# A change to a kernel

A Trainium2 kernel in raw Bass. Each change is traced through the code before it is run; then its result is given, and at the end why.

## The inputs

From the reference program:

~~~python
D_MODEL = 2048
BATCH = 1
SEQ = 256
DEPTH = 2
W_CONV = D_MODEL // 2
HEAD_DIM = 64
N_Q_HEADS = (D_MODEL // 2) // HEAD_DIM
N_KV_HEADS = N_Q_HEADS // 4
GQA_GROUP = N_Q_HEADS // N_KV_HEADS
W_ATT = N_Q_HEADS * HEAD_DIM
W_KV = N_KV_HEADS * HEAD_DIM
W_MIX = W_CONV + W_ATT
IN_SPLITS = [W_CONV, W_CONV, W_CONV, W_ATT, W_KV, W_KV, W_ATT]
W_IN = sum(IN_SPLITS)
CONV_WIDTH = 31
CONV_PAD = CONV_WIDTH // 2
WINDOW = 128
BLK = 128
NUM_BUCKETS = 32
MAX_DISTANCE = 128
PLE_DIM = 256
EPS = 1e-6
NEG = -1e30
DEPTH_2 = 1
D_MIX = D_MODEL
RWKV_HEAD = 64
RWKV_WIDTH = D_MIX // 2
RWKV_HEADS = RWKV_WIDTH // RWKV_HEAD
DECAY_LORA = 64
AAA_LORA = 64
GATE_LORA = 160
GN_EPS = 64e-5
QK_NOPE = 128
QK_ROPE = 64
V_HEAD = 128
MLA_WIDTH = D_MIX - RWKV_WIDTH
MLA_HEADS = MLA_WIDTH // V_HEAD
Q_LORA = 512
KV_LORA = 512
ROPE_THETA = 10000.0
Q_BLOCK = 128
D_FF = 5632
CONV_W = 3
NORM_EPS = 1e-6
NEG_INF = -1e30
D_IN = sum(IN_SPLITS_2)
_drawn_inputs = setup_inputs
def setup_inputs(seed=0):
    out = dict(first_inputs(seed))
    for name, value in second_inputs(seed + 1).items():
        if name != "x":
            out[name + "_2"] = value
    return out
def setup_inputs(seed=0):
    import zlib
    import numpy as np
    out = dict(_drawn_inputs(seed))
    spreads = {}
    factors = {'norm_g': 4.811,
     'conv_b': 3.686,
     'cln_g': 6.134,
     'cln_b': 7.198,
     'sink': 8.0,
     'pe_g': 3.612,
     'rwkv_w2_2': 32.399,
     'rwkv_k_k_2': 15.575,
     'rwkv_gn_w_2': 11.149,
     'rwkv_gn_b_2': 31.183,
     'mla_q_norm_g_2': 8.0,
     'mla_kv_norm_g_2': 5.586,
     'ffn_conv_b_2': 19.193,
     'rwkv_k_a_2': 3.38,
     'ffn_norm_g_2': 5.172}
    for name, (base, spread) in spreads.items():
        noise = np.random.default_rng([zlib.crc32(name.encode()), seed]).standard_normal(out[name].shape)
        drawn = base * np.exp(spread * noise) if base else spread * noise
        out[name] = jnp.asarray(drawn.astype(out[name].dtype))
    for name, factor in factors.items():
        out[name] = (out[name] * factor).astype(out[name].dtype)
    return out
~~~

## The kernel

This version passes the check below. Parts that the changes do not touch are left out, as marked.

~~~python
import numpy as np
from contextlib import ExitStack
import concourse.bass as bass
from concourse import mybir
F32 = mybir.dt.float32
F32R = mybir.dt.float32r
I32 = mybir.dt.int32
ALU = mybir.AluOpType
ACT = mybir.ActivationFunctionType
AX = mybir.AxisListType
P = 128
D = 2048
T = 256
KB = D // P
DEPTH = 2
HEADS, KV_HEADS, DH = 16, 4, 64
TAPS, PAD = 31, 15
BUCKETS, MAX_DIST, WINDOW = 32, 128, 128
CB = 1024 // P
# ... lines 20 to 29 left out
CH = 32
# ... lines 31 to 60 left out
class Sig:
    def __init__(self, ctx, nc, name):
        self.sem = ctx.enter_context(nc.semaphore(name))
# ... lines 64 to 68 left out
    def ahead(self, n):
        now = Sig.__new__(Sig)
        now.sem, now.base = self.sem, self.base
        self.base += n
        return now
# ... lines 74 to 106 left out
def program(nc, xT, pT, weights, params, sinks, rel_bias, lora, positions, consts, onehot, band_mask, masks, inv_freq, table, chunk_mats, out):
    ctx = ExitStack()
    with ctx:
# ... lines 110 to 136 left out
        t2 = place("t2", [P, T + 8])
        t3 = place("t3", [P, T + 8])
# ... lines 139 to 146 left out
        ps = ctx.enter_context(nc.psum_tensor("ps", [P, 8, 512], F32))
# ... lines 148 to 154 left out
        hi_done, lo_done, mm_done, ev_done = sig("hi_done"), sig("lo_done"), sig("mm_done"), sig("ev_done")
# ... lines 156 to 167 left out
        def sp_unit(sp, u0, j, i=0):
            sp.wait_ge(mm_done.sem, 4 * i + (u0 + j + 1))
            load_unit(sp, u0 + j + RING, None if isinstance(i, int) and i == 0 else 4 * i + (u0 + j + RING))
        def act_split(act, u0, j, i=0):
            v = u0 + j + LEAD
            act.wait_ge(raw_in[v % RING].sem, 16 * i + 16 * (v // RING + 1))
            act.activation(whi[:, v % RING, :], raw[:, v % RING, :], ACT.Copy).then_inc(hi_done.sem, 1)
        def dve_split(v_, u0, j, i=0, width=UNIT):
# ... lines 176 to 179 left out
        def pool_split(pool, u0, j, i=0):
# ... lines 181 to 189 left out
        cross_read = sig("cross_read")
# ... lines 191 to 200 left out
        def act_cross(act, u0, j, i, b, read):
            act.wait_ge(mm_done.sem, 4 * i + (u0 + j + 1))
            act.activation(crossed[:, b, :], ps[:, b, T:2 * T], ACT.Copy).then_inc(read.sem, 1)
        def pe_unit(pe, u0, j, i, op, kb=KB, k0=0, start=True, stop=True, bank=None, need=1, ready=None, wide=False, order=None):
            u = u0 + j
            pe.wait_ge(lo_done.sem, 4 * i + (u + 1))
            if need == 1 or start:
                pe.wait_ge(ev_done.sem, 4 * i + (u + 2 - need))
            b = u % 2 if bank is None else bank
            for n, k in enumerate(order or range(kb)):
                if ready is not None:
                    pe.wait_ge(*ready(k0 + k + 1))
                if wide:
                    mm = both_halves(pe, u, b, k * P, op, k0 + k, start and n == 0, stop and n == kb - 1)
                else:
                    mm = products(pe, u, ps[:, b, 0:T], k * P, op, k0 + k, start and n == 0, stop and n == kb - 1)
            mm.then_inc(mm_done.sem, 1)
        def units(eng, u0, n, body, chain=None, per=0, head=0):
# ... lines 219 to 266 left out
        def squares_pe(pe, src, stat):
            for c in range(KB):
                if c % 4 == 0:
                    pe.wait_ge(*sq_in(c // 4 + 1))
                mm = pe.matmul(ps[:, 7, 0:T], ones[:, :], src[:, c, :], start=c == 0, stop=c == KB - 1)
            mm.then_inc(stat[0].sem, 1)
        x_lo = sig("x_lo")
        def prologue():
            block = Stage()
            @block.sync
            def _(sp):
# ... lines 278 to 282 left out
                for dst, src in ((ones[:, :], consts[1, :, :]), (ident[:, :], consts[0, :, :]), (head_ones[:, :], consts[2, :, :]),
                                 (sink_b[:, :], sinks.to_broadcast([P, DEPTH * HEADS])),
                                 (rb[:, :], rel_bias), (oh[:, :], onehot), (bm[:, :], band_mask.to_broadcast([HEADS, 512]))):
                    sp.dma_start(dst, src).then_inc(loaded.sem, 16)
# ... lines 287 to 289 left out
            def _(act):
                def high(q):
                    act.wait_ge(*x_in[q](16))
                    for k in range(4 * q, 4 * q + 4):
                        act.activation(opnd[1][:, k, 0:T], hT[:, k, :], ACT.Copy, scale=par_of("norm_g", 0)[:, k:k + 1]).then_inc(hi_new.sem, 1)
                def split(v):
                    act.wait_ge(raw_in[v].sem, 16)
                    act.activation(whi[:, v, :], raw[:, v, :], ACT.Copy).then_inc(hi_done.sem, 1)
# ... lines 298 to 307 left out
            def _(v):
                v.memset(small[:, 0:1], 0.0).then_inc(ev_done.sem, 2)
# ... lines 310 to 331 left out
        def stat_here():
            return [x.ahead(1) for x in (stat_mm, stat_ms, stat_rt, rs_done)]
# ... lines 334 to 344 left out
        SLOTS = [("val", 0), ("glu", 0), ("v", 0), ("v", 1), ("k", 0), ("k", 1), ("val", 1), ("glu", 1)]
        for g in range(6):
            SLOTS += [("q", g), ("bz", g), ("val", g + 2), ("glu", g + 2)]
        SLOTS += [("q", 6), ("bz", 6), ("q", 7), ("bz", 7)] + [("az", c) for c in range(CB)]
        GATED = [m for m, (kind, n) in enumerate(SLOTS) if kind in ("glu", "bz", "az")]
        PAIRS = HEADS // 2
        taps_in_part = (8, 8, 8, 7)
        a_in = place("a_in", [P, T + 2 * PAD], at=arena)
        q_s = place("q_s", [P, 2, T], at=arena + 576)
        k_s = place("k_s", [P, 2, T], at=arena + 1088)
        v_s = place("v_s", [P, 2, T], at=arena + 1600)
        tok_s = place("tok_s", [P, 2, 2, T], at=arena + 1088)
        y_sq = place("y_sq", [P, 4, T], at=arena + 1088)
        bias_t = place("bias_t", [P, 2, 2, BAND], at=arena + 2112)
        flip_eye = place("flip_eye", [P, P], at=arena + 3648)
        y_ln = place("y_ln", [P, CB, T], at=arena + 4096)
        az = place("az", [P, CB, T], at=arena + 6144)
        bz_s = place("bz_s", [P, 3, T], at=arena + 8192)
        sm = place("sm", [P, 4, T + 1], at=arena + 8960)
        v_tok = place("v_tok", [P, 2, KV_HEADS * DH], at=arena + 9992)
        p_hl = place("p_hl", [P, PE_KB, 2 * T], F32R, at=arena + 10504)
        p_in = place("p_in", [P, PE_KB, T], at=arena + 11528)
        o_norm = place("o_norm", [P, 2, P], at=arena + 12040)
        att_probsT = [place(f"probsT{x}", [P, 8, P], at=area + x * KB * 2 * T) for x in range(2)]
        att_keysT = [place(f"keysT{x}", [P, KV_HEADS, T], at=area + x * KB * 2 * T + 8 * P) for x in range(2)]
        fr_counts = {"flip_in": 16, "p_in": 16, "p_hi": 1, "p_lo": 1, "gate": 24, "gated": 24, "conv": 1,
                     "tok": 1, "tok_read": 1, "turned": 1, "v_read": 1, "k_read": 1,
                     "sink": 8, "scores": 8, "biased": 8, "top": 8, "neg": 8, "exps": 8, "probsT": 8, "probsT_read": 8,
                     "out": 8, "normed": 8, "outT": 8, "mixed": 8, "hi": 8, "lo": 8,
                     "mean": 1, "centred": 1, "y_sq": 2, "var_mm": 2, "var": 1, "dev": 1, "inv": 1, "scaled": 1,
                     "affine": 8, "th": 8, "once": 8, "w": 8, "w_hi": 8, "w_lo": 8,
                     "e_even": 8, "e_odd": 6, "even_read": 8, "odd_read": 8}
        fr_sigs = {n: sig("fr_" + n) for n in fr_counts}
        ml, wi, ch, no = {}, {}, {}, {}
        def reuse_front_semaphores():
            over = iter(fr_sigs.values())
            for signals, names in ((ml, ("scores", "biased", "exps", "normed", "probsT", "probsT_read", "outT", "stored")),
                                   (wi, ("tok", "tok_read", "sc", "masked", "G", "G_read", "aq", "aq_read", "ry", "ry_read", "mn", "mn_read", "ends", "held")),
                                   (ch, ("state", "next", "y", "y_read")),
                                   (no, ("lora", "centred", "sq", "var", "ln", "rstd", "g", "gated", "hi", "mla"))):
                for n in names:
                    signals[n] = next(over).ahead(0)
        bias_ins = [sig(f"bias_in{x}") for x in range(2)]
        def phase_front(l, u0, op, nxt, ready=None, summed=None):
            conv_w = par_of("conv_w", l).rearrange("p (c k) -> p c k", k=TAPS + 1)
            g, b = par_of("cln_g", l), par_of("cln_b", l)
            sink = sink_b[:, l * HEADS:(l + 1) * HEADS]
            probsT, keysT = att_probsT[l % 2], att_keysT[l % 2]
            stat = stat_here()
# ... lines 394 to 399 stand in the diff
            def operand_ready(n):
                return fr["w_lo"](n) if n <= CB else fr["lo"](n - CB)
            stage.written = operand_ready
            @stage.sync
            def _(sp):
                def bias(h):
                    if h >= 2:
                        sp.wait_ge(*fr["biased"](h - 1))
                    row = table[2 * h:2 * h + 2, 0, :]
                    hankel = bass.AP(tensor=row.tensor, offset=row.offset + 1, ap=[[1, P], [512 * P, 2], [1, BAND]])
                    sp.dma_start(bias_t[:, h % 2, :, :], hankel).then_inc(bias_in[h % 2].sem, 16)
                if l == 0:
                    sp.wait_ge(*table_sb(1))
                    sp.dma_start(table[:, 0, :], tb[:, :]).then_inc(table_out.sem, 16)
                    sp.wait_ge(*table_out(16))
                else:
                    sp.wait_ge(*ready(KB))
                sp.dma_start(flip_eye[:, :], consts[3, :, :]).then_inc(fr["flip_in"].sem, 16)
                sp.dma_start(p_in[:, :, :], pT[l, :, :, :].rearrange("k p t -> p k t")).then_inc(fr["p_in"].sem, 16)
                bias(0)
                bias(1)
                for m in range(46):
                    sp_unit(sp, u0, m)
                    h = (m - 4) // 4
                    if m % 4 == 0 and 2 <= h < PAIRS:
                        bias(h)
            @stage.scalar
            def _(act):
                def gate(m):
                    kind, n = SLOTS[m]
                    src = {"glu": t1[:, 0:T], "bz": bz_s[:, n % 3, :], "az": az[:, n % CB, :]}[kind]
                    x = GATED.index(m)
                    act.wait_ge(ev_done.sem, u0 + m + 3)
                    if x:
                        act.wait_ge(*fr["gated"](x))
                    act.activation(ps[:, 6, 0:T], src, ACT.Tanh, scale=0.5).then_inc(fr["gate"].sem, 1)
                def put_sink(h):
                    dst = sm[:, :, T:T + 1].rearrange("p (e q) o -> p e (q o)", e=2)
                    act.activation(dst, spread(sink[:, 2 * h:2 * h + 2], 2, 2), ACT.Copy).then_inc(fr["sink"].sem, 1)
                def exps(h):
                    s = st[:, h % 3, :]
                    act.wait_ge(*fr["top"](h + 1))
                    act.activation(s[:, 4:8], s[:, 0:4], ACT.Copy, scale=-1.0).then_inc(fr["neg"].sem, 1)
                    act.wait_ge(*fr["neg"](h + 1))
                    for x in range(4):
                        ins = act.activation(sm[:, x, :], sm[:, x, :], ACT.Exp, bias=s[:, 4 + x:5 + x], accum_out=s[:, 12 + x:13 + x])
                    ins.then_inc(fr["exps"].sem, 1)
                    if h + 1 < PAIRS:
                        act.wait_ge(*fr["exps"](h + 1))
                        put_sink(h + 1)
                def probs(h):
# ... lines 451 to 453 left out
                    act.activation(probsT[:, :, :], ps[:, 2:4, :], ACT.Copy).then_inc(fr["probsT_read"].sem, 1)
                def high(h):
                    if l == 0 and h == 0:
                        act.wait_ge(*table_out(16))
                    act.wait_ge(*fr["mixed"](h + 1))
                    act.activation(nxt[:, CB + h, 0:T], ps[:, 7, 0:T], ACT.Copy).then_inc(fr["hi"].sem, 1)
                def affine(f):
                    y = ps[:, fin_bank[f % 2], 0:T]
                    if f == 0:
                        act.wait_ge(*fr["scaled"](1))
                    if f >= 2:
                        act.wait_ge(*fr["w_lo"](f - 1))
                    act.activation(y, y_ln[:, f, :], ACT.Identity, scale=g[:, f:f + 1], bias=b[:, f:f + 1]).then_inc(fr["affine"].sem, 1)
                    act.wait_ge(*fr["affine"](f + 1))
                    act.activation(th[f % 2][:, 0:T], y, ACT.Tanh, scale=0.5).then_inc(fr["th"].sem, 1)
                def conv_high(f):
                    if f == 0:
                        act.wait_ge(*fr["out"](PAIRS))
                    act.wait_ge(*fr["w"](f + 1))
                    act.activation(nxt[:, f, 0:T], ps[:, fin_bank[f % 2], T:2 * T], ACT.Copy).then_inc(fr["w_hi"].sem, 1)
                def even(n):
                    act.wait_ge(*fr["e_even"](n // 2 + 1))
                    act.activation(e_raw[:, n, :], ps[:, 2, 0:T], ACT.Copy, scale=0.5).then_inc(fr["even_read"].sem, 1)
                for m in range(46):
                    act_split(act, u0, m)
                    if m == 0:
                        stat_act(act, stat)
                    if m == 3:
                        act.wait_ge(*fr["p_in"](16))
                        act.activation(p_hl[:, :, 0:T], p_in[:, :, :], ACT.Copy).then_inc(fr["p_hi"].sem, 1)
                    if m == 7:
                        act.wait_ge(*fr["tok"](1))
                        act.activation(tok_s[:, :, :, :], ps[:, 2:4, :], ACT.Copy).then_inc(fr["tok_read"].sem, 1)
                        act.wait_ge(*fr["tok_read"](1))
                    if m == 8:
                        act.wait_ge(*fr["turned"](1))
                        act.activation(v_tok[:, :, :], ps[:, 4, :], ACT.Copy).then_inc(fr["v_read"].sem, 1)
                        act.activation(keysT[:, :, :], ps[:, 2:4, :], ACT.Copy).then_inc(fr["k_read"].sem, 1)
                        put_sink(0)
                    h, x = (m - 9) // 4, (m - 9) % 4
                    if x == 2 and 0 <= h < PAIRS:
                        exps(h)
                    if x == 0 and 1 <= h <= PAIRS:
                        probs(h - 1)
                    if x == 0 and 2 <= h <= PAIRS + 1:
                        high(h - 2)
                    if m == 38:
                        act.wait_ge(*fr["centred"](1))
                        act.activation(y_sq[:, :, :], y_ln[:, 0:4, :], ACT.Square).then_inc(fr["y_sq"].sem, 1)
                    if m == 39:
                        act.wait_ge(*fr["var_mm"](1))
                        act.activation(y_sq[:, :, :], y_ln[:, 4:8, :], ACT.Square).then_inc(fr["y_sq"].sem, 1)
# ... lines 506 to 511 stand in the diff
                        act.wait_ge(*fr["var"](1))
                        act.activation(t2[:, 0:T], t2[:, 0:T], ACT.Sqrt).then_inc(fr["dev"].sem, 1)
                    if m == 44:
                        even(0)
                        even(2)
                    if 41 <= m < 45:
                        affine(2 * (m - 41))
                        affine(2 * (m - 41) + 1)
                    if m == 44:
                        even(4)
                        even(6)
                    if m == 45:
                        for n in range(8, 16, 2):
                            even(n)
                        act.wait_ge(*fr["even_read"](8))
                        act.wait_ge(*fr["odd_read"](8))
                        act.activation(small[:, 5:6], small[:, 5:6], ACT.Copy).then_inc(ev_done.sem, 2)
            @stage.vector
            def _(v):
                link = dve_chain.start(v)
                if l == 0:
                    v.wait_ge(*table_sb(1))
                    v.memset(small[:, 5:6], 0.0)
                link(v.memset(a_in[:, 0:PAD], 0.0))
                link(v.memset(a_in[:, PAD + T:2 * PAD + T], 0.0))
                stat_dve(v, stat)
# ... lines 538 to 544 stand in the diff
                        dst = {"glu": t1[:, 0:T], "v": v_s[:, n % 2, :], "k": k_s[:, n % 2, :], "q": q_s[:, n % 2, :], "bz": bz_s[:, n % 3, :],
                               "az": az[:, n, :]}[kind]
                        ins = v.tensor_tensor(dst, src, rs[:, :], ALU.mult)
                    ins.then_inc(ev_done.sem, 1)
                def gated(m):
                    kind, n = SLOTS[m]
                    x = GATED.index(m)
                    v.wait_ge(*fr["gate"](x + 1))
                    dst, src = {"glu": (a_in[:, PAD:PAD + T], t0[:, 0:T]), "bz": (bz_s[:, n % 3, :], bz_s[:, n % 3, :]), "az": (az[:, n, :], az[:, n, :])}[kind]
                    v.scalar_tensor_tensor(dst, ps[:, 6, 0:T], 1.0, src, ALU.add, ALU.mult).then_inc(fr["gated"].sem, 1)
                    if kind == "glu":
                        v.wait_ge(*fr["gated"](x + 1))
                def conv(part, cc):
                    y = ps[:, 5, 0:T]
                    k0 = sum(taps_in_part[:part])
                    for k in range(k0, k0 + taps_in_part[part]):
                        taps, w = a_in[:, k:k + T], conv_w[:, cc, k:k + 1]
                        if k == 0:
                            link(v.tensor_scalar(y, taps, w, conv_w[:, cc, TAPS:TAPS + 1], ALU.mult, ALU.add))
                        elif k < TAPS - 1:
                            link(v.scalar_tensor_tensor(y, taps, w, y, ALU.mult, ALU.add))
                        else:
                            ins = v.scalar_tensor_tensor(y_ln[:, cc, :], taps, w, y, ALU.mult, ALU.add)
                            if cc == CB - 1:
                                ins.then_inc(fr["conv"].sem, 1)
                                v.wait_ge(*fr["conv"](1))
                            else:
                                link(ins)
                def biased(h):
                    s = st[:, h % 3, :]
                    v.wait_ge(*fr["scores"](h + 1))
                    v.wait_ge(*bias_in[h % 2](16 * (h // 2 + 1)))
                    v.wait_ge(*fr["sink"](h + 1))
                    if h:
                        v.wait_ge(*fr["probsT"](h))
                    for e in range(2):
                        rows = bias_t[:, h % 2, e, 0:T]
                        dims = [list(d) for d in rows.ap]
                        both = bass.AP(tensor=rows.tensor, offset=rows.offset, ap=[dims[0], [P, 2], [1, T]])
                        ins = v.scalar_tensor_tensor(sm[:, 2 * e:2 * e + 2, 0:T], ps[:, 2 + e, :].rearrange("p (q t) -> p q t", q=2), DH ** -0.5, both,
                                                     ALU.mult, ALU.add)
                    ins.then_inc(fr["biased"].sem, 1)
                    v.wait_ge(*fr["biased"](h + 1))
                    v.tensor_reduce(s[:, 0:4], sm[:, :, :], axis=AX.X, op=ALU.max).then_inc(fr["top"].sem, 1)
                def normed(h):
                    s = st[:, h % 3, :]
                    v.wait_ge(*fr["exps"](h + 1))
                    link(v.reciprocal(s[:, 24:28], s[:, 12:16]))
                    v.wait_ge(*fr["out"](h + 1))
# ... lines 594 to 617 left out
                def odd(n):
                    if n % 8 == 7:
                        v.wait_ge(mm_done.sem, u0 + 44 + n // 8 + 1)
# ... lines 621 to 623 left out
                for m in range(44):
# ... lines 625 to 648 left out
                    if m == 39:
                        v.wait_ge(*fr["var_mm"](2))
                        v.tensor_scalar(t2[:, 0:T], ps[:, 5, T:2 * T], 1.0 / (CB * P), EPS, ALU.mult, ALU.add).then_inc(fr["var"].sem, 1)
                    if m == 40:
                        v.wait_ge(*fr["dev"](1))
                        v.reciprocal(ps[:, 5, 0:T], t2[:, 0:T]).then_inc(fr["inv"].sem, 1)
# ... lines 655 to 677 left out
                conv_low(7)
                low_part(PAIRS - 1)
                odd(13)
                odd(15)
                dve_split(v, u0, 45)
                link.end()
            @stage.gpsimd
            def _(pool):
                pool.wait_ge(lo_done.sem, u0 + LEAD)
                units(pool, u0, 44, lambda j, i, m: pool_split(pool, u0, j, i))
            @stage.tensor
            def _(pe):
                def scores(h):
                    pe.wait_ge(ev_done.sem, u0 + SLOTS.index(("q", h)) + 3)
                    if h == 0:
                        pe.wait_ge(*fr["k_read"](1))
                    for e in range(2):
                        r = slice(DH * e, DH * e + DH)
                        for qb in range(2):
                            mm = pe.matmul(ps[:, 2 + e, qb * T:qb * T + T], q_s[r, h % 2, qb * P:qb * P + P], keysT[r, h // 2, :], start=True, stop=True)
                    mm.then_inc(fr["scores"].sem, 1)
                def transposes(h):
                    pe.wait_ge(*fr["exps"](h + 1))
                    for x in range(4):
                        for kb in range(2):
                            y = 2 * x + kb
                            mm = pe.transpose(ps[:, 2 + y // 4, (y % 4) * P:(y % 4) * P + P], sm[:, x, kb * P:kb * P + P], ident[:, :])
                    mm.then_inc(fr["probsT"].sem, 1)
                def values(h):
                    pe.wait_ge(*fr["probsT_read"](h + 1))
                    if h == 0:
                        pe.wait_ge(*fr["v_read"](1))
                    else:
                        pe.wait_ge(*fr["mixed"](h))
                    for x in range(4):
                        for kb in range(2):
                            mm = pe.matmul(ps[:, 4, x * DH:x * DH + DH], probsT[:, 2 * x + kb, :], v_tok[:, kb, DH * (h // 2):DH * (h // 2) + DH],
                                           start=kb == 0, stop=kb == 1)
                    mm.then_inc(fr["out"].sem, 1)
                def out_turned(h):
                    pe.wait_ge(*fr["normed"](h + 1))
                    for qb in range(2):
                        mm = pe.transpose(ps[:, 4, T + qb * P:T + qb * P + P], o_norm[:, qb, :], ident[:, :])
                    mm.then_inc(fr["outT"].sem, 1)
                def variance(x):
                    pe.wait_ge(*fr["y_sq"](x + 1))
                    for c in range(4):
                        mm = pe.matmul(ps[:, 5, T:2 * T], ones[:, :], y_sq[:, c, :], start=x == 0 and c == 0, stop=x == 1 and c == 3)
                    mm.then_inc(fr["var_mm"].sem, 1)
# ... lines 727 to 733 stand in the diff
                        pe.wait_ge(*summed(KB))
                        stat_pe(pe, stat)
                    if m == 6:
                        pe.wait_ge(ev_done.sem, u0 + 5 + 3)
                        for x, src in enumerate((v_s, k_s)):
                            for c in range(2):
                                for t in range(2):
                                    mm = pe.transpose(ps[:, 2 + x, t * T + c * P:t * T + c * P + P], src[:, c, t * P:t * P + P], ident[:, :])
                        mm.then_inc(fr["tok"].sem, 1)
                    if m == 7:
                        pe.wait_ge(*fr["tok_read"](1))
                        pe.wait_ge(*fr["flip_in"](16))
                        for t in range(2):
                            pe.matmul(ps[:, 4, t * T:t * T + T], flip_eye[:, :], tok_s[:, 0, 1 - t, :], start=True, stop=True)
                        for j in range(KV_HEADS):
                            for t in range(2):
                                keys = tok_s[:, 1, 1 - t, DH * j:DH * j + DH]
                                for e in range(2):
                                    dst = ps[DH * e:DH * e + DH, 2 + j // 2, (j % 2) * T + t * P:(j % 2) * T + t * P + P]
                                    mm = pe.matmul(dst, keys, flip_eye[:, :], start=True, stop=True)
                        mm.then_inc(fr["turned"].sem, 1)
                    h, x = (m - 9) // 4, (m - 9) % 4
                    if x == 0 and 1 <= h <= PAIRS:
                        values(h - 1)
                    if x == 0 and 0 <= h < PAIRS:
                        scores(h)
                    if x == 3 and 0 <= h < PAIRS:
                        transposes(h)
                    if x == 2 and 1 <= h <= PAIRS:
                        out_turned(h - 1)
                    if m == 36:
                        pe.wait_ge(*fr["conv"](1))
                        for c in range(CB):
                            mm = pe.matmul(ps[:, 5, 0:T], ones[:, :], y_ln[:, c, :], start=c == 0, stop=c == CB - 1)
                        mm.then_inc(fr["mean"].sem, 1)
                    if m in (38, 39):
                        variance(m - 38)
                pe.wait_ge(*fr["p_lo"](1))
                for n in range(KB):
                    u = u0 + 44 + n // 8
                    if n % 8 == 0:
                        pe.wait_ge(lo_done.sem, u + 1)
                    if n == 1:
                        pe.wait_ge(ev_done.sem, u0 + 43 + 3)
                    if n >= 2:
                        pe.wait_ge(*fr[("even_read", "odd_read")[n % 2]](n // 2))
                    for k in range(PE_KB):
                        mm = products(pe, u, ps[:, (2, 1)[n % 2], 0:T], (n % 8 * PE_KB + k) * P, p_hl, k, k == 0, k == PE_KB - 1)
                    if n % 8 == 7:
                        mm.then_inc(mm_done.sem, 1)
# ... lines 784 to 793 left out
        def residual_step(v, link, c, add, nxt, gain, new, written, summed):
            if summed is not None:
                v.wait_ge(summed.sem, summed.base + c)
            v.tensor_tensor(t3[:, 0:T], hT[:, c, :], add, ALU.add).then_inc(new.sem, 1)
            v.wait_ge(new.sem, new.base + c + 1)
            if nxt is not None and gain is not None:
                link(v.tensor_scalar(nxt[:, c, 0:T], t3[:, 0:T], gain[:, c, :], None, ALU.mult))
                v.scalar_tensor_tensor(nxt[:, c, T:2 * T], t3[:, 0:T], gain[:, c, :], nxt[:, c, 0:T].bitcast(F32), ALU.mult, ALU.subtract).then_inc(written.sem, 1)
            elif nxt is not None:
                link(v.tensor_scalar(nxt[:, c, 0:T], t3[:, 0:T], 1.0, None, ALU.mult))
                v.tensor_tensor(nxt[:, c, T:2 * T], t3[:, 0:T], nxt[:, c, 0:T].bitcast(F32), ALU.subtract).then_inc(written.sem, 1)
            if nxt is None and gain is not None:
                link(v.tensor_scalar(hT[:, c, :], t3[:, 0:T], gain[:, c, :], None, ALU.mult))
            else:
                link(v.tensor_scalar(hT[:, c, :], t3[:, 0:T], 1.0, None, ALU.mult))
        nx_done = sig("nx_done")
        def phase_residual(u0, op, nxt, gain=None, gated=False, per_block=1, kb=KB, e_gain=None, e_front=None, squares=0, ready=None, flip=0, wide=False, order=None):
            n_units = KB * per_block
            if e_gain is not None:
                e_gain = e_gain.rearrange("p (c o) -> p c o", o=1)
                stat = stat_here()
                e_squared, e_summed = e_sqd.ahead(KB), e_sumd.ahead(KB)
# ... lines 816 to 819 left out
            new = h_new.ahead(KB)
            written = nx_done.ahead(KB) if nxt is not None else None
            squared, summed = (sq_new.ahead(KB), sq_done.ahead(KB)) if squares else (None, None)
            head = 4 if ready is not None else 0
            read = cross_read.ahead(KB) if wide else None
# ... lines 825 to 830 left out
            def _(act):
                def body(j, i, m):
                    if not isinstance(i, int) or u0 + m + LEAD < NU:
                        act_split(act, u0, j, i)
                    if wide and (j + 1) % per_block == 0:
                        act_cross(act, u0, j, i, ((u0 + j) // per_block + flip) % 2, read)
                    if squares and (not isinstance(i, int) or m > 0):
                        square(j - 1, i)
                    if gated:
                        if isinstance(i, int) and m == 0:
                            act.wait_ge(ev_done.sem, u0 + 2)
                        act.wait_ge(mm_done.sem, 4 * i + (u0 + j + 1))
                        act.activation(t1[:, 0:T], ps[:, (u0 + j) % 2, 0:T], ACT.Tanh, scale=0.5).then_inc(ev_done.sem, 1)
                def square(j, i):
# ... lines 845 to 847 left out
                    if squares == 2:
                        act.activation(sq2[:, 0, :], t3[:, 0:T], ACT.Square)
                        act.activation(sq2[:, 1, :], t3[:, 0:T], ACT.Square, scale=second_gain[:, c, :]).then_inc(squared.sem, 1)
                    else:
                        act.activation(sq[:, :], t3[:, 0:T], ACT.Square).then_inc(squared.sem, 1)
# ... lines 853 to 870 left out
            def _(v):
# ... lines 872 to 874 left out
                def body(j, i, m):
# ... lines 876 to 878 left out
                    if (j + 1) % per_block == 0:
# ... lines 880 to 885 left out
                        if gated:
                            v.wait_ge(ev_done.sem, 4 * i + (u + 3))
                            link(v.scalar_tensor_tensor(t2[:, 0:T], t1[:, 0:T], 1.0, e_raw[:, c, :], ALU.add, ALU.mult))
                            residual_step(v, link, c, t2[:, 0:T], nxt, gain, new, written, summed)
                        elif wide:
                            x = (u // per_block + flip) % 2
                            v.wait_ge(read.sem, read.base + c + 1)
                            link(v.tensor_tensor(t2[:, 0:T], ps[:, x, 0:T], crossed[:, x, :], ALU.add))
                            v.memset(small[:, 1:2], 0.0).then_inc(ev_done.sem, per_block)
                            residual_step(v, link, c, t2[:, 0:T], nxt, gain, new, written, summed)
                        else:
                            v.wait_ge(mm_done.sem, 4 * i + (u + 1))
                            residual_step(v, link, c, ps[:, ((u + flip * per_block) // per_block) % 2, 0:T], nxt, gain, new, written, summed)
                            v.memset(small[:, 1:2], 0.0).then_inc(ev_done.sem, per_block)
                steps = (2 if nxt is not None else 1) + (1 if gated or wide else 0)
# ... lines 901 to 934 left out
            def _(pe):
                def body(j, i, m):
                    half = j % per_block
                    first, final = half == 0, half == per_block - 1
                    opening = isinstance(i, int) and m < per_block and ready is not None
                    pe_unit(pe, u0, j, i, op, kb=kb if per_block == 1 else KB, k0=half * KB, start=first, stop=final,
                            bank=((u0 + j) // per_block + flip) % 2, need=1 if flip and opening else per_block, ready=ready if opening else None, wide=wide, order=order if opening else None)
# ... lines 942 to 990 left out
        decay, cs, k_sq, k_inv, rk = t1, t2, t3, ssq, sq
        mx = {n: sig("mix_" + n) for n in ("lora_in", "mask_in", "prev", "got", "wa", "g", "lora_mm", "lora_t", "sqr", "cs", "exps", "sums", "top", "ln",
                                          "inv", "rk", "ready", "low_mm", "low_got", "low_out", "inst_in", "inst_ps", "solved", "sol_out", "cleared",
# ... lines 994 to 1004 left out
        def phase_mix(u0, op, ready, summed):
# ... lines 1006 to 1037 left out
            def _(act):
# ... lines 1039 to 1053 left out
                def decays(n):
                    act.wait_ge(*mx["cs"](n + 1))
                    if n:
                        act.wait_ge(*mx["ready"](n))
# ... lines 1058 to 1067 left out
                def highs(x):
                    for c in range(4):
                        act.wait_ge(*mx["lat_n"](4 * x + c + 1))
                        act.activation((c_kv, c_q)[x][:, c, 0:T], latent[:, 4 * x + c, :], ACT.Copy).then_inc(mx["lat_hi"].sem, 1)
                def evict_block(m, b):
# ... lines 1073 to 1075 left out
                    if m in (1, 2):
                        dst, src = vM[:, b, 512 * (m - 1):512 * m], ps[:, bank, :]
                    else:
                        dst = {0: kT, 3: kT, 4: qT, 5: qT, 6: qT}[m][:, {0: 0, 3: 4, 4: 8, 5: 0, 6: 4}[m] + b, :]
                        src = ps[:, bank, 0:T]
                    act.activation(dst, src, ACT.Copy).then_inc(blk_ev.sem, 1)
# ... lines 1082 to 1088 left out
                def swap_halves(a):
                    o = 32 * (a ^ 1)
                    if a >= 2:
                        act.activation(swapped[32 * a:32 * a + 32, 4, :], uS[o:o + 32, 26, :], ACT.Copy)
                    act.activation(swapped[32 * a:32 * a + 32, 0:4, :], qT[o:o + 32, 8:12, :], ACT.Copy).then_inc(mx["swap"].sem, 1)
                for j in range(IN2_UNITS):
# ... lines 1095 to 1113 left out
                    if j == 31:
                        act.wait_ge(ev_done.sem, u0 + 30 + 3)
                        act.wait_ge(*mx["ready"](RW_B))
                        act.activation(sqm_kv[:, :, :], latent[:, 0:4, :], ACT.Square).then_inc(mx["lat_sq"].sem, 1)
                    if j == 30:
                        act.wait_ge(*mx["inst_in"](16))
                        for x in range(2):
                            ins = act.activation(ps[:, 6 + x, :], inst[:, 512 * x:512 * x + 512], ACT.Copy)
# ... lines 1122 to 1127 left out
                act.wait_ge(mm_done.sem, last + 1)
                act.wait_ge(ev_done.sem, last + 3)
# ... lines 1130 to 1144 left out
                act.wait_ge(mm_done.sem, last + 5)
# ... lines 1146 to 1160 left out
                act.activation(k_pad[0:64, 0, :], k_pad[64:128, 1, :], ACT.Copy)
# ... lines 1162 to 1174 left out
            def _(v):
# ... lines 1176 to 1197 left out
                def shifted(j):
                    u, c = u0 + j, slot_block[j]
                    v.wait_ge(mm_done.sem, u + 1)
# ... lines 1201 to 1203 left out
                    v.scalar_tensor_tensor(ps[:, 6, 0:T], ps[:, u % 2, 0:T], cols[:, 32 + c:33 + c], rs[:, :], ALU.mult, ALU.mult).then_inc(ev_done.sem, 1)
                    v.wait_ge(*mx["prev"](j + 1))
                    v.wait_ge(ev_done.sem, u + 3)
                    v.scalar_tensor_tensor(uS[:, c, :], t0[:, 0:T], mu[:, c, :], ps[:, 6, 0:T], ALU.mult, ALU.add).then_inc(mx["got"].sem, 1)
                def direct(j):
                    u = u0 + j
                    v.wait_ge(mm_done.sem, u + 1)
                    v.tensor_tensor(uS[:, slot_block[j], :], ps[:, u % 2, 0:T], rs[:, :], ALU.mult).then_inc(ev_done.sem, 1)
# ... lines 1212 to 1234 left out
                def scaled(n):
# ... lines 1236 to 1239 left out
                    v.scalar_tensor_tensor(chunks, chunks, -1.0, e_pos[:, :, 0:CH], ALU.mult, ALU.mult).then_inc(mx["ready"].sem, 1)
                def lower_of(n):
# ... lines 1242 to 1244 left out
                    for c in range(4):
                        rows = slice(CH * c, CH * c + CH)
                        src = ps[rows, 4:6, 0:T].rearrange("p h (s t) -> p h s t", s=2)[:, :, :, CH * c:CH * c + CH]
                        dst = compact[rows, 4 * n:4 * n + 4, :].rearrange("p (s h) t -> p h s t", h=2)
                        mask = spread(spread(msk[rows, 0, CH * c:CH * c + CH], 2), 2)
                        ins = v.tensor_tensor(dst, src, mask, ALU.mult)
# ... lines 1251 to 1268 left out
                def latents(x):
# ... lines 1270 to 1273 left out
                    for c in range(4):
                        src = latent[:, 4 * x + c, :]
                        v.scalar_tensor_tensor(src, src, gains[x][:, c:c + 1], ps[:, b, T:2 * T], ALU.mult, ALU.mult).then_inc(mx["lat_n"].sem, 1)
# ... lines 1277 to 1340 left out
                v.wait_ge(mm_done.sem, last + 1)
# ... lines 1342 to 1368 left out
                v.memset(small[:, 1:2], 0.0).then_inc(ev_done.sem, UP_UNITS)
                link.end()
            @stage.tensor
            def _(pe):
# ... lines 1373 to 1390 left out
                def lower_pe(n):
                    pe.wait_ge(*mx["ready"](n + 1))
# ... lines 1393 to 1400 left out
                def latent_sums(x):
                    b, src = (2, sqm_kv) if x == 0 else (lat_bank[0], sqm_q)
                    pe.wait_ge(*mx["lat_sq"](x + 1))
                    for c in range(4):
                        mm = pe.matmul(ps[:, b, 0:T], ones[:, :], src[:, c, :], start=c == 0, stop=c == 3)
                    mm.then_inc(mx["lat_mm"].sem, 1)
                for j in range(IN2_UNITS):
                    pe_unit(pe, u0, j, 0, op, ready=ready if j == 0 else None)
# ... lines 1409 to 1428 left out
                pe.wait_ge(ev_done.sem, last + 3)
                for m in range(UP_UNITS):
# ... lines 1431 to 1455 left out
                    pe.matmul(ps[:, dummy, 0:1], ones[:, :], ones[:, 0:1], start=True, stop=True).then_inc(mm_done.sem, 1)
            return stage
        def head_sums(pe, src, half):
            for n in range(4 * half, 4 * half + 4):
                mm = pe.matmul(ps[:, 2 + n // 2, (n % 2) * T:(n % 2) * T + T], head_ones[:, :], src[:, n, :], start=True, stop=True)
# ... lines 1461 to 1466 left out
        def phase_mla():
            scale = (NOPE + ROPE) ** -0.5
            with nc.Block() as block:
# ... lines 1470 to 1511 left out
                def _(act):
# ... lines 1513 to 1518 left out
                    for h in range(MLA_H):
# ... lines 1520 to 1524 left out
                        act.activation(pTm[:, h % 2, :, :], ps[:, 4 + h % 2, 0:3 * P].rearrange("p (x k) -> p x k", x=3), ACT.Copy).then_inc(ml["probsT_read"].sem, 1)
# ... lines 1526 to 1566 left out
        def phase_within():
            items = [(pair, sc) for pair in range(RW_B) for sc in range(2)]
            with nc.Block() as block:
                @block.gpsimd
                def _(pool):
                    for pair in range(RW_B):
                        factor = spread(pc[:, pair, :], CH, 2).rearrange("p (s c) t -> p s c t", s=2)
                        for x, src in enumerate((a_gate, k_)):
                            ins = pool.tensor_tensor(chunk_ends[:, pair, :, x, :].rearrange("p s (c t) -> p s c t", t=CH),
                                                     src[:, pair, :].rearrange("p (s c t) -> p s c t", s=2, t=CH), factor, ALU.mult)
                        ins.then_inc(wi["ends"].sem, 1)
                @block.tensor
                def _(pe):
                    def transposed(n):
# ... lines 1581 to 1585 left out
                        for x, src in enumerate((kk[:, pair, t], v_[:, pair, t], chunk_ends[:, pair, sc, 0, :], chunk_ends[:, pair, sc, 1, :])):
                            mm = pe.transpose(ps[:, 2, x * P:x * P + P], src, ident[:, :])
# ... lines 1588 to 1639 left out
                def _(act):
                    def tokens_read(n):
# ... lines 1642 to 1646 left out
                        act.activation(tokA[:, y, :, 0:DH], ps[:, 2, 0:P].rearrange("p (h d) -> p h d", h=2), ACT.Copy)
                        act.activation(tokV[:, y, :], ps[:, 2, P:2 * P], ACT.Copy)
                        act.activation(chunk_ends[:, pair, sc, :, :], ps[:, 2, 2 * P:4 * P].rearrange("p (x d) -> p x d", x=2), ACT.Copy).then_inc(wi["tok_read"].sem, 1)
                    tokens_read(0)
                    for n, (pair, sc) in enumerate(items):
                        y = n % 2
                        act.wait_ge(*wi["G"](n + 1))
                        act.activation(tokA[:, y, :, DH:P], ps[:, 5, 0:P].rearrange("p (h d) -> p h d", h=2), ACT.Copy).then_inc(wi["G_read"].sem, 1)
# ... lines 1655 to 1657 left out
                        act.activation(aq[:, y, :, :], ps[:, 5, P:3 * P].rearrange("p (h d) -> p h d", h=2), ACT.Copy).then_inc(wi["aq_read"].sem, 1)
# ... lines 1659 to 1735 left out
        def phase_norm(op):
# ... lines 1737 to 1740 left out
            with nc.Block() as block:
# ... lines 1742 to 1759 left out
                def _(act):
                    act.activation(op[:, 8:16, 0:T], y_mla[:, :, :], ACT.Copy).then_inc(no["mla"].sem, 1)
# ... lines 1762 to 1770 left out
                    for h in range(2):
                        act.wait_ge(*no["gated"](h + 1))
                        act.activation(half(op, h)[:, :, 0:T], half(y, h), ACT.Copy).then_inc(no["hi"].sem, 1)
# ... lines 1774 to 1806 left out
        def phase_ffn_up(u0, blocks, c0, op, ready=None, summed=None):
# ... lines 1808 to 1810 left out
            stat = stat_here() if ready is not None else None
            conv_done, tanh, written, read = ff_t.ahead(blocks), ff_a.ahead(blocks), hl_done.ahead(blocks), cross_read.ahead(n_units)
# ... lines 1813 to 1818 left out
            def _(act):
                def body(j, i, m):
                    act_split(act, u0, j, i)
                    if ready is not None and isinstance(i, int) and m == 0:
                        stat_act(act, stat)
                    act_cross(act, u0, j, i, (u0 + j) % 2, read)
                    if j % 2:
                        act.wait_ge(conv_done.sem, conv_done.base + 2 * i + j // 2 + 1)
                        act.activation(t2[:, 0:T], t1[:, 0:T], ACT.Tanh, scale=0.5).then_inc(tanh.sem, 1)
                units(act, u0, n_units, body, head=4)
            @stage.vector
            def _(v):
                link = dve_chain.start(v)
                link(v.memset(t0[:, 0:2], 0.0))
                def body(j, i, m):
# ... lines 1834 to 1836 left out
                    if ready is not None and isinstance(i, int) and m == 0:
                        stat_dve(v, stat)
                    v.wait_ge(read.sem, read.base + 4 * i + (j + 1))
                    v.tensor_tensor(sq[:, :], ps[:, u % 2, 0:T], crossed[:, u % 2, :], ALU.add).then_inc(ev_done.sem, 1)
                    v.wait_ge(ev_done.sem, 4 * i + (u + 3))
# ... lines 1842 to 1846 left out
                    else:
                        link(v.scalar_tensor_tensor(t3[:, 0:T], sq[:, :], 0.5, rs[:, :], ALU.mult, ALU.mult))
                        v.wait_ge(tanh.sem, tanh.base + c + 1)
                        link(v.scalar_tensor_tensor(t1[:, 0:T], t2[:, 0:T], 1.0, t1[:, 0:T], ALU.add, ALU.mult))
                        link(v.tensor_tensor(t3[:, 0:T], t1[:, 0:T], t3[:, 0:T], ALU.mult))
                        link(v.tensor_scalar(act_hl[:, c, 0:T], t3[:, 0:T], 1.0, None, ALU.mult))
                        v.tensor_tensor(act_hl[:, c, T:2 * T], t3[:, 0:T], act_hl[:, c, 0:T].bitcast(F32), ALU.subtract).then_inc(written.sem, 1)
# ... lines 1854 to 1857 left out
            def _(pe):
                def body(j, i, m):
                    first = isinstance(i, int) and m == 0
                    pe_unit(pe, u0, j, i, op, need=2 if first and ready is None else 1, ready=ready if first else None, wide=True)
                    if first and ready is not None:
# ... lines 1863 to 1866 left out
        def phase_out(summed):
            stat, new = stat_here(), h_new.ahead(4)
# ... lines 1869 to 1889 left out
        ready = summed = None
        stages = [prologue()]
        for l in range(DEPTH):
            cur = 1 - l % 2
            front = phase_front(l, u, opnd[cur], opnd[1 - cur], ready, summed)
# ... lines 1895 to 1897 left out
            mixed = phase_residual(u, opnd[1 - cur], opnd[cur], e_gain=par_of("pe_g", l), e_front=front.fr, wide=True, ready=front.written,
                                   order=[8, 9, 10, 11, 12, 13, 14, 0, 1, 2, 3, 4, 5, 6, 7, 15])
            u += 16
            gated = phase_residual(u, opnd[cur], opnd[1 - cur], in2_gain if last else par_of("norm_g", l + 1), gated=True,
                                   squares=1 + last, ready=mixed.written)
            u += 16
            stages += [mixed, gated]
            ready, summed = gated.written, gated.summed
        together(*stages, phase_mix(u, opnd[1], ready, summed))
# ... lines 1907 to 1912 left out
        mixed = phase_residual(u, opnd[1], opnd[0], par_of("ffn_g"), squares=1, wide=True)
# ... lines 1914 to 1916 left out
        down = phase_residual(u, act_hl, None, per_block=2, ready=up.written, flip=1, wide=True)
# ... lines 1918 to 1920 left out
        down2 = phase_residual(u, act_hl, None, par_of("final_g2"), kb=FF_CHUNKS[1], squares=1, ready=up2.written)
# ... lines 1922 to 2047 left out
~~~

## The check

Each version is built for the chip and then run in the instruction-level simulator with its race detector on. The run must end, and the outputs must be finite and agree with the reference within bounds. A version can fail by a data race, a semaphore race, a deadlock, NaN or inf, wrong values, a read of memory that it has not written, or a refusal by the build. The simulator fills memory that was never written with NaN and refuses most reads of bytes that still belong to an earlier tile. The race detector takes semaphore waits and drains, with what follows from them, as order. Queue order serves between TensorE's matmuls and transposes, except in the row-tile case below; on another engine it does not order a compute instruction's write after an earlier compute instruction's read, whatever the distance. It also counts as data races, when nothing orders them, two engines on one PSUM bank and 32-partition quadrant, reads included; two matmuls from different row tiles of one tiling mode into one bank and quadrant; and two Pool instructions in which different Q7 cores both read or both write the same 16 partitions, the cores being counted from each operand's start partition. A wait on an engine's compute instruction covers its earlier compute instructions. Most reads of SBUF or PSUM bytes last written under another tensor's name are refused, padding included.

## Change 1, to the kernel above

~~~diff
--- before.py
+++ after.py
@@ -394,6 +394,8 @@
             fr = {n: x.ahead(fr_counts[n]) for n, x in fr_sigs.items()}
             bias_in = [x.ahead(16 * 4) for x in bias_ins]
             th = (t1, t3)
+            halves = (t2, t3)
+            read = cross_read.ahead(36)
             fin_bank = (5, 3)
             stage = Stage()
             stage.fr = fr
@@ -506,6 +508,11 @@
                     if 42 <= m:
                         conv_high(2 * (m - 42))
                         conv_high(2 * (m - 42) + 1)
+                    if m < 36:
+                        act.wait_ge(mm_done.sem, u0 + m + 1)
+                        if m >= 2:
+                            act.wait_ge(ev_done.sem, u0 + m + 1)
+                        act.activation(halves[m % 2][:, 0:T], ps[:, (u0 + m) % 2, T:2 * T], ACT.Copy).then_inc(read.sem, 1)
                     if m in GATED:
                         gate(m)
                     if m == 40:
@@ -538,7 +545,13 @@
                 def evict(m):
                     kind, n = SLOTS[m]
                     src = ps[:, (u0 + m) % 2, 0:T]
-                    v.wait_ge(mm_done.sem, u0 + m + 1)
+                    if m < 36:
+                        v.wait_ge(*read(m + 1))
+                        v.wait_ge(ev_done.sem, u0 + m + 2)
+                        src = ps[:, 5, T:2 * T]
+                        link(v.tensor_tensor(src, ps[:, (u0 + m) % 2, 0:T], halves[m % 2][:, 0:T], ALU.add))
+                    else:
+                        v.wait_ge(mm_done.sem, u0 + m + 1)
                     if kind == "val":
                         ins = v.scalar_tensor_tensor(t0[:, 0:T], src, 0.5, rs[:, :], ALU.mult, ALU.mult)
                     else:
@@ -727,7 +740,7 @@
                 if l == 0:
                     pe.wait_ge(*x_lo(KB))
                 for m in range(44):
-                    pe_unit(pe, u0, m, 0, op, ready=ready if m == 0 else None)
+                    pe_unit(pe, u0, m, 0, op, ready=ready if m == 0 else None, wide=m < 36)
                     if m == 0 and l == 0:
                         squares_pe(pe, sqs[0], stat)
                     elif m == 0:
~~~

### Trace

1. The diff, hunk by hunk.
- Setup: `halves = (t2, t3)` and `read = cross_read.ahead(36)`.
- ACT loop, m < 36: waits on `mm_done` and (m >= 2) `ev_done`, copies `ps[:, (u0 + m) % 2, T:2 * T]` into `halves[m % 2]`, increments `read`. It stands after `exps`, `probs`, `high` and before `gate(m)`.
- DVE `evict`, m < 36: waits on `read` and `ev_done`, adds the bank's two halves into `ps[:, 5, T:2 * T]`, and takes that as `src`.
- PE: `wide=m < 36`, so `both_halves` fills both halves of bank 0 or 1.

2. Are the products right? `wide` leaves two column halves, and the wide residual adds `ps[:, x, 0:T]` and `crossed[:, x, :]`, the copy of `T:2 * T`. The new evict adds the same two things. The operand has its hi part in `0:T` and its lo part in `T:2 * T`, as `residual_step` writes them. For l = 0, PE waits `x_lo(KB)` before the loop. The body of `both_halves` is left out, but the wide residual stages depend on the same sum.

3. Operand rules. The add reads one PSUM tensor (bank 0/1) and one SBUF tensor; the following multiply reads bank 5 and `rs`. The Trainium skill's PSUM page allows a VectorE instruction one PSUM tensor input, and both comply. The output to bank 5 is fp32, a 4-byte dtype. `t2` and `t3` are `[P, T + 8]`, so `0:T` is inside. No allocation is added.

4. `ev_done` arithmetic. It starts at 2 (prologue memset), so after unit u it is u + 3. ACT at m waits u0 + m + 1: unit u0 + m - 2 is evicted. At m = 2 this is unit u0, the last reader of `halves[0]`; at m = 17, unit u0 + 15; at m = 35, unit u0 + 33. The increment is on the evict's second instruction, and a wait on it covers the earlier add. The write after read on `halves` closes.

5. Bank 5 `T:2 * T` write after read: `evict(m)` waits u0 + m + 2, the value after `evict(m - 1)`. At m = 0 it is u0 + 2, reached by the previous stage or the prologue. No self-wait is impossible. The read after write is carried by `link`, the same wrapper that carries the wide residual's add into `t2` before `residual_step` reads it.

6. Banks 0 and 1. PE unit m waits `ev_done` >= u0 + m + 1, so `evict(m - 2)` is done, and that evict waited `read(m - 1)`, the ACT copy of m - 2. ACT reads before DVE reads the same bank because of `read(m + 1)`. Three engines on one bank are therefore in a chain PE, ACT, DVE, PE. At m = 36 the unit is narrow; its start clears the bank's bits, and it waits for `evict(34)`.

7. First trips: who touched `t2` and `t3` before m = 0 and 1? For l = 1 the previous gated residual has DVE read `t3` last in the `hT` write, after `written`. Its `ev_done` comes from ACT, so `mm_done` alone does not cover that read. Does anything else? At m = 0 ACT runs `stat_act` before the new copy; the signals are `stat_mm, stat_ms, stat_rt, rs_done`, so ACT's root takes its input from a DVE increment that follows those earlier DVE instructions. The bodies are left out, but that handshake covers the `hT` read. For l = 0 the same handshake follows the prologue's DVE work.

8. Other users of `t2`, `t3` inside the stage: `t2` is written by DVE at m = 39 and rooted at m = 40, after `evict(34)`. `th = (t1, t3)` has ACT write `t3` from m = 41; ACT's `gate(35)` already waited `ev_done` u0 + 38, so `evict(35)` has read `t3`. `glu` uses `t0` and `t1`, which are not touched. Lines 594 to 617 are left out; the visible attention chain runs in `sm`, `st` and banks 2, 3, 4 and 7.

9. Bank 5 against PE. PE's `mean` at m = 36 writes `ps[:, 5, 0:T]`, the same bank and quadrants as `evict(35)`. Its unit wait covers only `evict(34)`. The mean's own wait is `conv(1)`, incremented by the last tap of cc = 7. The last glu is slot 31, and its taps come in four parts. If the parts run in iterations 32 to 35 after the evict, `conv(1)` covers `evict(35)`. If they ran in 31 to 34, a bank conflict would be possible. Lines 625 to 648 decide it and are left out. PE placing the mean at 36 fits the former.

10. `variance` writes bank 5 `T:2 * T` at 38, through `y_sq`, hence `centred`, hence DVE work after the mean; by then all of the sum's uses are past. Conv's `y` in `0:T` is on DVE only, and a different column range.

11. Deadlock. ACT's copy for m now stands after `exps` and `high`, and DVE's `evict(m)` waits for it. So anything ACT awaits from DVE in iteration m before that copy must come before `evict(m)`. Try h = 0: scores on PE at 9, `exps(0)` on ACT at 11, so `biased(0)` must come before `evict(11)`, say in DVE iteration 9 or 10. Transposes follow at 12, `probs(0)` and `values(0)` at 13, `out_turned(0)` at 15, `high(0)` at 17, so `normed(0)` fits 14 and `mixed(0)` fits 15 or 16. The visible stages step one per m, leaving 10, 14 and 16 for DVE. A `biased` placed at 11 or `mixed` at 17, after the evict, would close a cycle; those calls are in left-out lines.

12. The printed waits of ACT elsewhere: m = 7 waits `tok(1)`, from PE m = 6, which needs `evict(5)` and so `read(6)`, ACT m = 5. m = 8 waits `turned(1)` from PE m = 7, needing `tok_read`, already issued. `probs(h)` at 13 + 4h waits the transposes at 12 + 4h. `gate(m)` waits `evict(m)`, after the copy in ACT order. None cycles.

13. `read` counts: 36 increments in m = 0 to 35, 36 reserved, waits 1 to 36. The next user, the wide residual, takes `cross_read.ahead(KB)` after the front is constructed, so its base lies past the 36. ACT alone increments it, in order. `*read(m + 1)` uses the same call form as the `fr` signals.

14. Weighing. The printed waits close the copy buffers, the sum in bank 5, banks 0 and 1 and the counts. The riskiest access is `evict(35)` in bank 5 against the mean, closed by `pe.wait_ge(*fr["conv"](1))` if the last conv part follows that evict. Next is the possible ACT/DVE cycle of step 11. Both rest on left-out placements whose visible neighbours fit a correct order. The forecast is a pass.

Verdict before the run: it passes the check (chance of passing: 75 in 100).

### Result

The version passed the check. It also gave the right result on a Trainium2 chip.

## Why change 1 passed

A near version failed with a data race:

~~~text
RaceCondition: Single-core race (core 0)
WRITE(ps) without proper synchronization with prior op READ(ps) which is DVE instruction #27, but this WRITE is only synchronized with DVE instructions through #26.
Prior Instruction I-2568 : DVE TensorScalarPtr wait:S[dve_step]>=3 out=[dt.float32@t0_61_set:[[264, 128], [1, 256]]] in=[dt.float32@ps_set+2816:[[4096, 128], [1, 256]], 0.5, dt.float32@rs_58_set:[[256, 128], [1, 256]]] op0=AluOpType.mult reverse0=False op1=AluOpType.mult reverse1=False apply_transpose=False is_tensor_scalar_addr=False is_scalar_tensor_tensor=True is_tensor_tensor_scan=False negate_second_output=False  update:S[ev_done]++1
[cut]
~~~

From that version to this one:

~~~diff
--- before.py
+++ after.py
@@ -548,4 +548,5 @@
                     if m < 36:
                         v.wait_ge(*read(m + 1))
+                        v.wait_ge(ev_done.sem, u0 + m + 2)
                         src = ps[:, 5, T:2 * T]
                         link(v.tensor_tensor(src, ps[:, (u0 + m) % 2, 0:T], halves[m % 2][:, 0:T], ALU.add))
~~~

The fragile place is the single scratch area `src = ps[:, 5, T:2 * T]`. Every evict below 36 writes it with the add, and the following multiply reads it, so the next evict's add overwrites bytes that an earlier DVE instruction read. The checker's stated rule decides: on DVE, queue order does not order a write after an earlier read.

`v.wait_ge(ev_done.sem, u0 + m + 2)` supplies the order. The count starts at 2 and the multiply of unit u raises it to u + 3, so the value u0 + m + 2 means that evict(m - 1)'s multiply is complete.

The near version lacks only that wait. Its message names a DVE read at `ps_set+2816`, which is 5 * 512 + 256, the start of that area, with output `t0`: the "val" multiply. That reader updates `ev_done`, not the chain's `dve_step`, and the later write was synchronized only through #26, one short of the reader #27. The writer is not printed; it is likely the next evict's add. `read` comes from ACT after the PE unit, and at m = 1 neither ACT's printed waits nor the PE unit's wait of u0 + 2 covers evict(0)'s multiply.

The trace in hindsight. The forecast was right. Step 5 decided it: it gives the value u0 + m + 2 as that after evict(m - 1), which is the order the near version lacked. Step 14 ranked the bank 5 mean as riskiest; that was a doubt of its own, not this line.

Steps 2, 7, 9, 10 and 11 rest on left-out code: the body of `both_halves`, the statistics handshake, the place of the last conv part, the `centred` increment, and the places of `biased` and `mixed`. The pass settles that the simulator met no conflict or cycle at steps 9 and 11, and no race at step 7; the chip run adds a right result there. Step 8's gate(35) recounts: slot 35 is a "bz", waiting u0 + 38.

To carry over. When one scratch area is rewritten on each trip of a DVE loop, check that a wait from which the last reader's completion follows, or an explicit drain, precedes the next write; a chain that stops at the instruction before that reader does not cover it.
